# Rework of the seven-product down projection (weight sums by accumulating DMA, transposed product form, deferred combine, DRAM accumulation) and retuning of the first modulation phase

A Trainium2 kernel in Tile, reviewed for correctness before it was run.

## The reference

~~~python
import math
import jax, jax.numpy as jnp
from jax import lax
import numpy as np
D_MODEL = 2048
BATCH = 1
SEQ = 512
DEPTH = 1
HEAD_DIM = 128
N_HEADS_SB = 8
N_HEADS_DSA = 8
N_IDX_HEADS = 16
IDX_DIM = 64
TOPK_MAX = 256
D_FF = 5632
CONV_WIDTH = 3
N_BUCKETS = 32
MAX_DISTANCE = 128
Q_BLOCK = 128
EPS = 1e-6
W_SB = N_HEADS_SB * HEAD_DIM
W_DSA = N_HEADS_DSA * HEAD_DIM
IN_SIZES = (W_SB, W_SB, W_SB, W_DSA, W_DSA, W_DSA,
            N_IDX_HEADS * IDX_DIM, IDX_DIM, N_IDX_HEADS, D_MODEL, D_MODEL)
P_IN = 3 * W_SB + 3 * W_DSA + N_IDX_HEADS * IDX_DIM + IDX_DIM + N_IDX_HEADS + 2 * D_MODEL
kernel_name = 'hybrid_stickbreak_dsa_convffn_block'
def rms_norm(x, g):
    xf = x.astype(jnp.float32)
    y = xf * lax.rsqrt(jnp.mean(xf * xf, axis=-1, keepdims=True) + EPS)
    return (y * g.astype(jnp.float32)).astype(x.dtype)
def modulate(h, shift, scale):
    return h * (1.0 + scale[:, None, :]) + shift[:, None, :]
def split_columns(z):
    cuts, acc = [], 0
    for s in IN_SIZES[:-1]:
        acc += s
        cuts.append(acc)
    return jnp.split(z, cuts, axis=-1)
def rel_bucket(dist):
    n = jnp.maximum(dist, 0)
    max_exact = N_BUCKETS // 2
    nf = jnp.maximum(n, 1).astype(jnp.float32)
    large = max_exact + (jnp.log(nf / max_exact) / math.log(MAX_DISTANCE / max_exact)
                         * (N_BUCKETS - max_exact)).astype(jnp.int32)
    large = jnp.minimum(large, N_BUCKETS - 1)
    return jnp.where(n < max_exact, n, large)
def stick_breaking_attention(q, k, v):
    B, S, H, Dh = q.shape
    n_blk = S // Q_BLOCK
    kf = k.astype(jnp.float32)
    vf = v.astype(jnp.float32)
    key_pos = jnp.arange(S)
    scale = HEAD_DIM ** -0.5
    def block(i):
        start = i * Q_BLOCK
        qb = lax.dynamic_slice_in_dim(q, start, Q_BLOCK, axis=1).astype(jnp.float32)
        z = jnp.einsum('bqhd,bshd->bhqs', qb, kf) * scale
        q_pos = start + jnp.arange(Q_BLOCK)
        causal = key_pos[None, :] < q_pos[:, None]
        log_beta = jax.nn.log_sigmoid(z)
        log_keep = jnp.where(causal, jax.nn.log_sigmoid(-z), 0.0)
        suffix = lax.cumsum(log_keep, axis=3, reverse=True) - log_keep
        a = jnp.where(causal, jnp.exp(log_beta + suffix), 0.0)
        return jnp.einsum('bhqs,bshd->bqhd', a, vf)
    out = lax.map(block, jnp.arange(n_blk))
    return out.transpose(1, 0, 2, 3, 4).reshape(B, S, H * Dh).astype(q.dtype)
def indexer_sparse_attention(q, k, v, q_idx, k_idx, w_idx, rel_bias):
    B, S, H, Dh = q.shape
    n_blk = S // Q_BLOCK
    n_sel = min(TOPK_MAX, S // 4)
    kf = k.astype(jnp.float32)
    vf = v.astype(jnp.float32)
    kif = k_idx.astype(jnp.float32)
    key_pos = jnp.arange(S)
    scale = HEAD_DIM ** -0.5
    idx_scale = IDX_DIM ** -0.5
    gather = jax.vmap(lambda arr, ix: arr[ix])
    def block(i):
        start = i * Q_BLOCK
        q_pos = start + jnp.arange(Q_BLOCK)
        qi = lax.dynamic_slice_in_dim(q_idx, start, Q_BLOCK, axis=1).astype(jnp.float32)
        wi = lax.dynamic_slice_in_dim(w_idx, start, Q_BLOCK, axis=1).astype(jnp.float32)
        per_head = jax.nn.relu(jnp.einsum('bqhd,bsd->bqhs', qi, kif) * idx_scale)
        score = jnp.einsum('bqh,bqhs->bqs', wi, per_head)
        causal = key_pos[None, :] <= q_pos[:, None]
        score = jnp.where(causal[None], score, -jnp.inf)
        _, sel = lax.top_k(score, n_sel)
        valid = sel <= q_pos[None, :, None]
        k_sel = gather(kf, sel)
        v_sel = gather(vf, sel)
        qb = lax.dynamic_slice_in_dim(q, start, Q_BLOCK, axis=1).astype(jnp.float32)
        logits = jnp.einsum('bqhd,bqkhd->bhqk', qb, k_sel) * scale
        bias = rel_bias.astype(jnp.float32)[rel_bucket(q_pos[None, :, None] - sel)]
        logits = logits + bias.transpose(0, 3, 1, 2)
        logits = jnp.where(valid[:, None], logits, -jnp.inf)
        p = jax.nn.softmax(logits, axis=-1)
        return jnp.einsum('bhqk,bqkhd->bqhd', p, v_sel)
    out = lax.map(block, jnp.arange(n_blk))
    return out.transpose(1, 0, 2, 3, 4).reshape(B, S, H * Dh).astype(q.dtype)
def causal_dwconv(a, w, b):
    S = a.shape[1]
    ap = jnp.pad(a, ((0, 0), (CONV_WIDTH - 1, 0), (0, 0)))
    y = b
    for j in range(CONV_WIDTH):
        y = y + ap[:, j:j + S, :] * w[j]
    return y
def setup_inputs(seed: int = 0) -> dict:
    key = jax.random.key(seed)
    ks = jax.random.split(key, 20)
    f32 = jnp.float32
    def nrm(k, shape, fan_in):
        return jax.random.normal(k, shape, f32) * fan_in ** -0.5
    return {
        'x': jax.random.normal(ks[0], (BATCH, SEQ, D_MODEL), f32),
        'c': jax.random.normal(ks[1], (BATCH, D_MODEL), f32),
        'w_ada': 0.5 * nrm(ks[2], (DEPTH, D_MODEL, 6 * D_MODEL), D_MODEL),
        'b_ada': 0.01 * jax.random.normal(ks[3], (DEPTH, 6 * D_MODEL), f32),
        'g_mix': 1.0 + 0.05 * jax.random.normal(ks[4], (DEPTH, D_MODEL), f32),
        'w_in': nrm(ks[5], (DEPTH, D_MODEL, P_IN), D_MODEL),
        'w_o_sb': nrm(ks[6], (DEPTH, W_SB, D_MODEL), W_SB),
        'w_o_dsa': nrm(ks[7], (DEPTH, W_DSA, D_MODEL), W_DSA),
        'w_out': nrm(ks[8], (DEPTH, D_MODEL, D_MODEL), D_MODEL),
        'rel_bias': 0.5 * jax.random.normal(ks[9], (N_BUCKETS, N_HEADS_DSA), f32),
        'g_ffn': 1.0 + 0.05 * jax.random.normal(ks[10], (DEPTH, D_MODEL), f32),
        'w_gate': nrm(ks[11], (DEPTH, D_MODEL, D_FF), D_MODEL),
        'w_up': nrm(ks[12], (DEPTH, D_MODEL, D_FF), D_MODEL),
        'conv_w': nrm(ks[13], (DEPTH, CONV_WIDTH, D_FF), CONV_WIDTH),
        'conv_b': 0.01 * jax.random.normal(ks[14], (DEPTH, D_FF), f32),
        'w_down': nrm(ks[15], (DEPTH, D_FF, D_MODEL), D_FF),
        'g_final': 1.0 + 0.05 * jax.random.normal(ks[16], (D_MODEL,), f32),
    }
def reference(x, c, w_ada, b_ada, g_mix, w_in, w_o_sb, w_o_dsa, w_out, rel_bias,
              g_ffn, w_gate, w_up, conv_w, conv_b, w_down, g_final):
    B, S, _ = x.shape
    c_act = jax.nn.silu(c)
    for l in range(DEPTH):
        mod = c_act @ w_ada[l] + b_ada[l]
        sh1, sc1, gt1, sh2, sc2, gt2 = jnp.split(mod, 6, axis=-1)
        h = modulate(rms_norm(x, g_mix[l]), sh1, sc1)
        z = h @ w_in[l]
        (q_sb, k_sb, v_sb, q_ds, k_ds, v_ds, q_ix, k_ix, w_ix,
         gate_sb, gate_ds) = split_columns(z)
        hs = (B, S, N_HEADS_SB, HEAD_DIM)
        hd = (B, S, N_HEADS_DSA, HEAD_DIM)
        o_sb = stick_breaking_attention(q_sb.reshape(hs), k_sb.reshape(hs), v_sb.reshape(hs))
        o_ds = indexer_sparse_attention(
            q_ds.reshape(hd), k_ds.reshape(hd), v_ds.reshape(hd),
            q_ix.reshape(B, S, N_IDX_HEADS, IDX_DIM), k_ix,
            w_ix * (N_IDX_HEADS ** -0.5), rel_bias)
        merged = (jax.nn.sigmoid(gate_sb) * (o_sb @ w_o_sb[l])
                  + jax.nn.sigmoid(gate_ds) * (o_ds @ w_o_dsa[l]))
        x = x + gt1[:, None, :] * (merged @ w_out[l])
        h = modulate(rms_norm(x, g_ffn[l]), sh2, sc2)
        a = causal_dwconv(h @ w_gate[l], conv_w[l], conv_b[l])
        y = (jax.nn.silu(a) * (h @ w_up[l])) @ w_down[l]
        x = x + gt2[:, None, :] * y
    return rms_norm(x, g_final)
_drawn_inputs = setup_inputs
def setup_inputs(seed=0):
    import zlib
    import numpy as np
    out = dict(_drawn_inputs(seed))
    spreads = {}
    factors = {'b_ada': 5.336, 'g_mix': 5.743, 'rel_bias': 4.001, 'g_ffn': 3.661, 'conv_b': 25.533}
    for name, (base, spread) in spreads.items():
        noise = np.random.default_rng([zlib.crc32(name.encode()), seed]).standard_normal(out[name].shape)
        drawn = base * np.exp(spread * noise) if base else spread * noise
        out[name] = __import__('jax').numpy.asarray(drawn.astype(out[name].dtype))
    for name, factor in factors.items():
        out[name] = (out[name] * factor).astype(out[name].dtype)
    return out
~~~

## The kernel before

This version passed the check below.

Parts that the change does not touch are left out, as marked.

~~~python
import math
from contextlib import ExitStack
import numpy as np
import concourse.bass as bass
import concourse.tile as tile
from concourse import mybir
from concourse._compat import with_exitstack
from concourse.masks import make_identity
F32 = mybir.dt.float32
F32R = mybir.dt.float32r
AF = mybir.ActivationFunctionType
OP = mybir.AluOpType
S = 512
D = 2048
KT = D // 128
TT = S // 128
HD = 128
NH = 8
NIX = 16
DIX = 64
NSEL = 128
DFF = 5632
FT = DFF // 128
NB = 32
EPS = 1e-6
C_QSB, C_KSB, C_VSB = 0, 1024, 2048
C_QDS, C_KDS, C_VDS = 3072, 4096, 5120
C_QIX, C_KIX, C_GSB, C_GDS = 6144, 7168, 7248, 9296
SH1, SC1, GT1, SH2, SC2, GT2 = range(6)
FILL = -3.3e38
CAUSAL = -3.0e38
NEG = -1.0e30
TAB = 640
NSLOT = 65
AHEAD = 20
LEAD = 10
AHEAD = 10
OF = 2
SP0 = 22
ORD = (0,2,1,3)
GR = (1,2,2,2,2,2,2,2,1)
PLAIN = 4
DELAY = 3
IXY = 8
R0 = 1
R1 = 8
RT = 4
PD = 6
TKS = 0
TKN = 2
C0 = 2
RM = 1
ROOM = 3
ROOM2 = 5
DSF = 8
OP1 = 0
PW = 0
MPE = 'vvv'
MPF = 'vvv'
MPN = 3
DSK = 4
OSE = 'pppp'
MSE = 'vvvv'
PM = 'pppppv'
R1N = 4
HF = 1
SUP = 'vppp'
SUP1 = 'pppp'
SCE = 'vp'
S1E = 'pp'
HA = 2
CH = (8,8,6)
PA = 2
PB = 2
YE = 'vvppn'
FR = 1
NS2 = 3
LC = 8
LC1 = 5
ADP = 'vvvvvvvvvvvvvvvv'
RF0 = 4
CAPS = (0,0,0,0,1,1,1,2,2,3,4,4,5,6,7,8)
PK = 10
SC0 = 4
LS = 8
L0 = 1
# ... lines 87 to 96 left out
def block_kernel(ctx, tc, x, c, w_ada, b_ada, g_mix, w_in, w_o_sb, w_o_dsa, w_out, rel_bias,
# ... lines 98 to 101 left out
    def pool(name, bufs, space=None):
        kw = {} if space is None else {"space": space}
        return ctx.enter_context(tc.tile_pool(name=name, bufs=bufs, **kw))
# ... lines 105 to 112 left out
    def T(dt=F32):
        return slots.tile([128, 512], dt, tag="slot", name="slot")
    def ps():
        return psum.tile([128, 512], F32, tag="ps", name="ps")
    def dump(name, ap):
        if dbg is not None:
            dbg(name, ap)
    steps = []
    units, raws, summed_, parts, at = [], [], [], [], [0]
    def U(w, k0, nk, c0, nn, fn, early=False):
        steps.append(((w, k0, nk, c0, nn, early), fn))
        units.append(steps[-1][0])
    def US(w, k0, c0, fn):
        steps.append(((w, k0, 4, c0, 256, "seven"), fn))
        units.append(steps[-1][0])
    def UR(w, k0, c0, fn):
        steps.append(((w, k0, 2, c0, 512, "right"), fn))
        units.append(steps[-1][0])
    def F(fn):
        steps.append((None, fn))
    front, back, side, rate = [], [], [], [1, 1]
    credit = [0]
    def advance(q, n=1):
        while q and n > 0:
            try:
                next(q[0])
                n -= 1
            except StopIteration:
                q.pop(0)
    def drain(q):
        while q:
            advance(q)
    def seven_blocks(r, kind):
        q = 2 if kind == "seven" else 1
        return r.rearrange("p (q b c) -> p q b c", q=q, b=8)
    def load(spec):
        w, k0, nk, c0, nn, kind = spec
        raw = wraw.tile([128, 2048], F32, tag="raw", name="raw")
        if kind in ("seven", "right"):
            q = 2 if kind == "seven" else 1
            for i in range(q):
                k = 128 * (k0 + 2 * i)
                o = 2048 // q * i + 1024 // q
                nc.sync.dma_start(raw[:, o:o + 1024 // q].rearrange("p (k n) -> p k n", n=nn),
                                  w[k:k + 256, c0:c0 + nn].rearrange("(k p) n -> p k n", p=128))
            return raw
        r = raw[:, 0:nk * nn]
        cols = c0 if isinstance(c0, tuple) else (c0,)
        m = nn // len(cols)
        for i, c in enumerate(cols):
            nc.sync.dma_start(r.rearrange("p (k n) -> p k n", n=nn)[:, :, m * i:m * (i + 1)],
                              w[128 * k0:128 * (k0 + nk), c:c + m].rearrange("(k p) n -> p k n", p=128))
        return r
    def sums_of(r, spec):
        kind = spec[5]
        if kind not in ("seven", "right"):
            return
        b = seven_blocks(r, kind)
        n, c = b.shape[1], b.shape[3]
        shared = b[:, :, 7:8].to_broadcast([128, n, 2, c])
        if kind == "seven":
            nc.vector.tensor_add(b[:, :, 2:4], b[:, :, 5:7], shared)
            nc.vector.tensor_add(b[:, :, 1], b[:, :, 3], b[:, :, 5])
            nc.vector.tensor_add(b[:, :, 0], b[:, :, 4], b[:, :, 1])
        else:
            nc.vector.tensor_sub(b[:, :, 2:4], shared, b[:, :, 5:7])
            nc.vector.tensor_sub(b[:, :, 1], b[:, :, 5], b[:, :, 3])
            nc.vector.tensor_sub(b[:, :, 0], b[:, :, 4], b[:, :, 1])
    def convert(r, spec):
        nn, kind = spec[4], spec[5]
        h = wsp.tile([128, 1792], F32R, tag="wh", name="wh")
        l = wsp.tile([128, 1792], F32R, tag="wl", name="wl")
        if kind in ("seven", "right"):
            b = seven_blocks(r, kind)
            n, c = b.shape[1], b.shape[3]
            f = b[:, :, 0:7].rearrange("p q b c -> p q (b c)")
            hf = h.rearrange("p (q f) -> p q f", q=n)
            nc.scalar.copy(hf, f)
            nc.vector.tensor_sub(l.rearrange("p (q f) -> p q f", q=n), f, hf.bitcast(F32))
            return tuple(v.rearrange("p (q b c) -> p q b c", q=n, b=7) for v in (h, l))
        h, l = h[:, 0:r.shape[1]], l[:, 0:r.shape[1]]
        nc.scalar.copy(h, r)
        (nc.gpsimd if kind else nc.vector).tensor_sub(l, r, h.bitcast(F32))
        return h.rearrange("p (k n) -> p k n", n=nn), l.rearrange("p (k n) -> p k n", n=nn)
    def ahead():
        def loads(n):
            while len(raws) < min(n, len(units)):
                raws.append(load(units[len(raws)]))
        def sums(n):
            while len(summed_) < min(n, len(units)):
                k = len(summed_)
                sums_of(raws[k], units[k])
                summed_.append(k)
        while len(parts) < min(at[0] + 3, len(units)):
            n = len(parts)
            loads(n + 3)
            sums(n + 2)
            parts.append(convert(raws[n], units[n]))
            raws[n] = None
    def run():
        for spec, fn in steps:
            if spec is None:
                fn()
                continue
            ahead()
            fn(*parts[at[0]])
            parts[at[0]] = None
            at[0] += 1
            advance(front, rate[1])
            advance(side)
            credit[0] += rate[0]
            advance(back, int(credit[0]))
            credit[0] -= int(credit[0])
    xn = [[T() for _ in range(4)] for _ in range(TT)]
    rows = T()[:, 0:128]
    cv = const.tile([128, KT], F32, name="cv")
# ... lines 229 to 235 left out
    GROUPS = [(sum(GR[:i]), sum(GR[:i + 1])) for i in range(len(GR))]
# ... lines 237 to 240 left out
    def first_load(n):
        while len(first_raw) < min(n, len(first_cols)):
            k0, k1, k, nk = first_cols[len(first_raw)]
            raw = T().rearrange("p (k v n) -> p k v n", k=nk, v=2)
            for i in range(nk):
                nc.sync.dma_start(raw[:, i], wav2[:, k + i, SH1:SC1 + 1, 128 * k0:128 * k1])
            first_raw.append(raw)
    first_load(8)
    ident = const.tile([128, 128], F32, name="ident")
    make_identity(nc, ident)
    ones = const.tile([128, 128], F32, name="ones")
# ... lines 252 to 259 left out
    ones_r = const.tile([128, 128], F32R, name="ones_r")
    nc.vector.tensor_copy(ones_r, cst[:, 0:128])
    tri_r = const.tile([128, 128], F32R, name="tri_r")
    nc.vector.tensor_copy(tri_r, cst[:, 128:256])
    past_r = const.tile([128, 128], F32R, name="past_r")
    nc.vector.tensor_copy(past_r, cst[:, 256:384])
    ident_r = const.tile([128, 128], F32R, name="ident_r")
    nc.vector.tensor_copy(ident_r, ident)
    mask = const.tile([128, 1280], F32, name="mask")
# ... lines 269 to 272 left out
    c_act = const.tile([128, KT], F32, name="c_act")
    nc.scalar.activation(c_act, cv, AF.Silu)
    vecs = const.tile([128, 128], F32, name="vecs")
    pv = ps()
    nc.tensor.transpose(pv[:, 0:128], rows, ident)
    nc.vector.tensor_copy(vecs, pv[:, 0:128])
    def mm3(o, sh, sl, mh, ml, start, stop, skip=False):
        nc.tensor.matmul(o, lhsT=sh, rhs=mh, start=start, stop=False, skip_group_check=skip)
        nc.tensor.matmul(o, lhsT=sh, rhs=ml, start=False, stop=False, skip_group_check=skip)
        nc.tensor.matmul(o, lhsT=sl, rhs=mh, start=False, stop=stop, skip_group_check=skip)
    def proj_t(w, c0, nt, acts, done, k0=0, k1=KT, width=128, early=False, before=None):
        st = {}
        def go(h, l, kk, nk):
            if kk == k0:
                st["b"] = [ps() for _ in range(nt)]
            for k in range(kk, kk + nk):
                ah, al = acts[k]
                for n in range(nt):
                    c = slice(n * width, (n + 1) * width)
                    mm3(st["b"][n][0:width, :], h[:, k - kk, c], l[:, k - kk, c], ah, al, k == k0, k == k1 - 1)
            if kk + nk == k1:
                done(st["b"])
        for kk in range(k0, k1, 4):
            nk = min(4, k1 - kk)
            if before is not None:
                F(lambda kk=kk: before(kk))
            U(w, kk, nk, c0, nt * width, lambda h, l, kk=kk, nk=nk: go(h, l, kk, nk), early)
    def proj_n(w, c0, acts, done):
        st = {}
        def go(h, l, kk):
            if kk == 0:
                st["b"] = [ps() for _ in range(2)]
            for k in range(kk, kk + 4):
                ah, al = acts[k]
                for t in range(TT):
                    s = slice(128 * t, 128 * (t + 1))
                    o = st["b"][t // 2][:, 256 * (t % 2):256 * (t % 2) + 256]
                    mm3(o, ah[:, s], al[:, s], h[:, k - kk, :], l[:, k - kk, :], k == 0 and t % 2 == 0, k == KT - 1 and t % 2 == 1, True)
            if kk + 4 == KT:
                done(st["b"])
        for kk in range(0, KT, 4):
            U(w, kk, 4, c0, 256, lambda h, l, kk=kk: go(h, l, kk))
    PRODUCTS = {"L": ((6, 0), (4, 1), (0, 2), (5, 6), (2, 3), (1, 4), (3, 5)),
                "R": ((0, 6), (1, 4), (6, 5), (2, 0), (3, 3), (4, 1), (5, 2))}
    ROOMS = (6, 0, 5, 2, 3, 1, 4)
    def room_of(banks, i):
        return banks[i // 2][:, 256 * (i % 2):256 * (i % 2) + 256]
    def right_sums(f0, f1, engines="ppvv"):
        t12, t34 = T(), T()
        a, b = slice(0, 256), slice(256, 512)
        e1, e3, e2, e4 = (nc.gpsimd if e == "p" else nc.vector for e in engines)
        e1.tensor_sub(t12[:, a], f1[:, b], f1[:, a])
        e3.tensor_sub(t34[:, a], f0[:, b], f1[:, b])
# ... lines 326 to 328 left out
    def right_parts(f0, f1, t12, t34, put, engines="vvv"):
        a, b = slice(0, 256), slice(256, 512)
        one = T(F32R)
        nc.scalar.copy(one[:, a], f1[:, a])
        nc.vector.tensor_sub(one[:, b], f1[:, a], one[:, a].bitcast(F32))
        res = [(one[:, a], one[:, b])]
        for t, e in zip((f0, t12, t34), engines):
            h, l = T(F32R), T(F32R)
            nc.scalar.copy(h, t)
            (nc.gpsimd if e == "p" else nc.vector).tensor_sub(l, t, h.bitcast(F32))
            res += [(h[:, a], l[:, a]), (h[:, b], l[:, b])]
        put.append(res)
    def right_factors(f0, f1, put):
        right_parts(f0, f1, *right_sums(f0, f1), put)
    def seven_products(banks, left, right, first, last, form="L"):
        for i, (a, b) in enumerate(PRODUCTS[form]):
            mm3(room_of(banks, ROOMS[i]), *left(a), *right[b], first and i < 4, last and i in (0, 4, 5, 6), True)
    def plain_products(banks, h, l, act, last):
        ah, al = act
        for i, u, t in ((0, 0, 0), (5, 0, 1), (2, 1, 0), (7, 1, 1)):
            c, s = slice(128 * u, 128 * u + 128), slice(256 * t, 256 * t + 256)
            mm3(room_of(banks, i), h[:, c], l[:, c], ah[:, s], al[:, s], False, last, True)
    def combine(banks, each=None, mixed=False, form="L"):
        c0, c1, w = T(), T(), T()
        a, b = slice(0, 256), slice(256, 512)
        def two(x):
            return x.rearrange("p (u c) -> p u c", u=2)
        def twice(x):
            return x[:, None, :].to_broadcast([128, 2, 256])
        nc.scalar.copy(w[:, a], banks[3][:, a])
        nc.vector.tensor_add(two(c0), two(banks[0]), twice(w[:, a]))
        nc.vector.tensor_add(w[:, b], banks[2][:, a], c0[:, b])
        if form == "L":
            nc.vector.tensor_sub(c0[:, b], c0[:, b], banks[1][:, b])
        else:
            nc.vector.tensor_add(c0[:, b], banks[1][:, b], c0[:, b])
        nc.vector.tensor_add(c0[:, b], banks[2][:, b], c0[:, b])
        if each is not None:
            each(0, c0)
        (nc.vector.tensor_sub if form == "L" else nc.vector.tensor_add)(two(c1), two(banks[1]), twice(w[:, b]))
        if mixed:
            nc.vector.tensor_add(c1[:, b], banks[3][:, b], c1[:, b])
        if each is not None:
            each(1, c1)
        return c0, c1
    def proj_seven(ws, factors, before=None, k1=KT, plain=None, k2=None):
        st = [None] * len(ws)
        k2 = k1 if k2 is None else k2
        def go(h, l, i, k0):
            if k0 == 0:
                st[i] = [ps() for _ in range(4)]
            for q in range(2):
# ... lines 381 to 389 left out
        for k0 in range(0, k1, 4):
            if before is not None:
                F(lambda k0=k0: before(k0))
            for i, (w, c0, _) in enumerate(ws):
                if k0 < k2:
                    US(w, k0, c0, lambda h, l, i=i, k0=k0: go(h, l, i, k0))
# ... lines 396 to 408 left out
    modv = const.tile([128, 96], F32, name="modv")
    def adas():
        todo = [(v, 512 * g, k) for v in (GT1, SC2, SH2, GT2) for g in range(4) for k in range(KT)]
        raw, ends = [], []
        def get(n):
            while len(raw) < min(n, len(todo)):
                v, c0, k = todo[len(raw)]
# ... lines 416 to 436 left out
    def gate2_rows(c0, acc):
# ... lines 438 to 445 left out
        gt2_d.append(dram.tile([128, 512], F32, name=f"gt2_{len(gt2_d)}"))
# ... lines 447 to 455 left out
    smix = const.tile([128, KT], F32, name="smix")
    sffn = const.tile([128, KT], F32, name="sffn")
    def rstd_of(ssq, n):
        m = small.tile([128, n], F32, tag="rs", name="rs_m")
        nc.vector.tensor_scalar(m, ssq, 1.0 / D, EPS, op0=OP.mult, op1=OP.add)
        sq = small.tile([128, n], F32, tag="rs", name="rs_q")
        nc.scalar.activation(sq, m, AF.Sqrt)
        y = small.tile([128, n], F32, tag="rs", name="rs_y")
        nc.vector.reciprocal(y, sq)
        u = small.tile([128, n], F32, tag="rs", name="rs_u")
# ... lines 466 to 468 left out
        r = small.tile([128, n], F32, tag="rs", name="rs_r")
        nc.vector.tensor_mul(r, y, u)
        return r
    def spread(r, both=False):
        pb = ps()
        for t in range(TT):
# ... lines 475 to 482 left out
    def modulate(tiles, rb, put):
        us = {}
        def first(i):
            src, s, _ = tiles[i]
            us[i] = T()
            nc.vector.scalar_tensor_tensor(us[i], src, s, rb, op0=OP.mult, op1=OP.mult)
        first(0)
        for i, (_, _, sh) in enumerate(tiles):
# ... lines 491 to 498 left out
            else:
                nc.vector.scalar_tensor_tensor(l, u, sh, h.bitcast(F32), op0=OP.add, op1=OP.subtract)
            put.append((h, l))
    hT, xT, xr, xT_d = [], [], [], []
    rb1 = []
    modv2 = modv[:, 0:2 * KT].rearrange("p (v a) -> p v a", v=2)
    def first_norm():
        nc.scalar.preload_act_table_set("sqrt_and_others")
        ssq = const.tile([128, TT, 4], F32, name="ssq")
        for g in range(4):
# ... lines 509 to 511 left out
            if g == 3:
                ss1 = const.tile([128, TT], F32, name="ss1")
                nc.vector.tensor_reduce(out=ss1, in_=ssq, op=OP.add, axis=mybir.AxisListType.X)
                r1 = rstd_of(ss1, TT)
            for d in range(4 * g, 4 * g + 4):
# ... lines 517 to 522 left out
                else:
                    nc.scalar.copy(xT[d], pt)
        xn.clear()
        rb1.append(spread(r1))
    def scaled(d1):
        for d in range(len(xr), min(d1, KT)):
            xr.append(T())
            nc.vector.tensor_mul(xr[d], xT[d], rb1[0])
    fin, seen = [], [0]
    ON_PE = (1, 4, 6)
    def on_pe(p, a, c, first=False, last=False):
        w = a.shape[2] // 128
        for j in range(2 * w):
            nc.tensor.matmul(p[:, j:j + 1], lhsT=a[:, j // w, 128 * (j % w):128 * (j % w + 1)], rhs=c,
                             start=first and j == 0, stop=last, skip_group_check=True)
    def first_ada():
        for n, (k0, k1, k, nk) in enumerate(first_cols):
            first_load(n + min(AHEAD, 22 - len(hT)))
            w = k1 - k0
            if k == 0:
                acc, p, first = None, ps(), True
            for i in range(nk):
                a = first_raw[n][:, i]
                c = c_act[:, k + i:k + i + 1]
                if k + i < PK if k0 == 0 else (k + i) % 8 in ON_PE:
                    on_pe(p, a, c, first)
                    first = False
                elif acc is None:
                    acc = T()[:, 0:256 * w].rearrange("p (v n) -> p v n", v=2)
                    nc.vector.tensor_scalar(acc, a, c, None, op0=OP.mult)
                else:
                    nc.vector.scalar_tensor_tensor(acc, a, c, acc, op0=OP.mult, op1=OP.add)
            first_raw[n] = None
            if k + nk == KT:
                fin.append((p, acc, first))
                p = acc = None
            seen[0] += 1
            yield
    def hidden(k0, k1):
        while not fin:
            advance(back)
        p, acc, first = fin.pop(0)
        while late:
            evac(*late.pop())
        n = k1 - k0
        on_pe(p, acc, ones[:, 0:1], first, True)
        nc.vector.tensor_add(modv2[:, :, k0:k1], p[:, 0:2 * n].rearrange("p (v a) -> p v a", v=2),
                             vecs[:, 0:2 * KT].rearrange("p (v a) -> p v a", v=2)[:, :, k0:k1])
        nc.vector.scalar_tensor_tensor(smix[:, k0:k1], modv[:, SC1 * KT + k0:SC1 * KT + k1], 1.0,
                                       vecs[:, 96 + k0:96 + k1], op0=OP.add, op1=OP.mult)
        for d in range(k0, k1):
            s, b = smix[:, d:d + 1], modv[:, SH1 * KT + d:SH1 * KT + d + 1]
            h, l, u = T(F32R), T(F32R), xr[d]
            nc.scalar.activation(h, u, AF.Identity, scale=s, bias=b)
            if d == 0:
                y = T()
                nc.vector.tensor_scalar(y, u, s, b, op0=OP.mult, op1=OP.add)
                u = y
            else:
# ... lines 582 to 590 left out
    FIRST = [(C_QIX, 512, [(2, 256, 128, False), (3, 384, 128, False), (0, 0, 128, True), (1, 128, 128, True)]),
# ... lines 592 to 595 left out
    FIRST = [FIRST[i] for i in ORD]
# ... lines 597 to 603 left out
    def first_go(h, l, gi, tiles):
        k0, k1 = GROUPS[gi]
        for key, off, w, stay in tiles:
            if not stay:
                p = ps()[0:w, :]
            elif gi == 0:
# ... lines 610 to 612 left out
            for k in range(k0, k1):
                mm3(p, h[:, k - k0, off:off + w], l[:, k - k0, off:off + w], *hT[k],
                    k == 0 if stay else k == k0, k == KT - 1 if stay else k == k1 - 1)
            if late:
                evac(*late.pop())
            if not stay:
                late.append((key, p, gi, w))
            paced(gi)
    def spill(d1):
        for d in range(len(xT_d), min(d1, len(xr))):
            xT_d.append(dram.tile([128, 512], F32, name=f"xT{d}"))
# ... lines 624 to 626 left out
    def paced(gi):
        if gi + 1 == len(GROUPS):
            return
        steps_of[gi] = steps_of.get(gi, 0) + 1
        goal = base[gi + 1] + LEAD + steps_of[gi] * (base[gi + 2] - base[gi + 1]) // sum(len(f[2]) for f in FIRST)
        if len(hT) < GROUPS[gi + 1][1]:
            goal = min(goal, base[gi + 2])
        while seen[0] < min(goal, base[-1]):
            advance(back)
    base = [sum(16 // (2 // (b - a)) for a, b in GROUPS[:g]) for g in range(len(GROUPS) + 1)]
    def start():
        nonlocal rate
        rate[0] = 0
        while len(raws) < 3:
            raws.append(load(units[len(raws)]))
        first_load(16)
        first_norm()
        ahead()
        scaled(SC0)
        back.append(first_ada())
        hidden(*GROUPS[0])
        hidden_rest_()
    F(start)
    for gi, (k0, k1) in enumerate(GROUPS):
        for i, (c0, nn, tiles) in enumerate(FIRST):
            if i == len(FIRST) - OF and gi + 1 < len(GROUPS):
                F(lambda g=gi + 1: hidden(*GROUPS[g]))
            if i == len(FIRST) - OF2:
                F(hidden_rest_)
            U(w_in, k0, k1 - k0, c0, nn, lambda h, l, gi=gi, tiles=tiles: first_go(h, l, gi, tiles))
            F(lambda d=k1 + 4: scaled(d))
            F(lambda d=4 * gi + i - SP0: spill(d))
    def first_end():
        rate[0] = 1
        while late:
            evac(*late.pop())
        spill(KT)
    F(first_end)
    ix = {}
    def indexer():
        qix = [None] * 8
        for n in (0, 1, 4, 5, "kw", 2, 3):
            if n == 2:
                yield
            if n == "kw":
                pk = part.pop(n)
                kih, kil = T(F32R), T(F32R)
                for r in (0, 64):
                    nc.scalar.copy(kih[r:r + 64, :], pk[0:64, :])
                    nc.vector.tensor_sub(kil[r:r + 64, :], pk[0:64, :], kih[0:64, :].bitcast(F32))
                wix = T()[0:16, :]
# ... lines 678 to 689 left out
        wq = const.tile([128, TT, NIX], F32, name="wq")
# ... lines 691 to 721 left out
    def top_keys(i, score):
        n = 128 * (i + 1)
        for k in range(NSEL // 8):
            m8 = small.tile([128, 8], F32, tag="m8", name="m8")
# ... lines 726 to 733 left out
    def distances():
        rb_s = const.tile([NB, NH], F32, name="rb_s")
        nc.sync.dma_start(rb_s, rel_bias)
        rev_d = dram.tile([NH, TAB], F32, name="rev_d")
# ... lines 738 to 751 left out
        for hd in range(NH):
            sk = dram.tile([128, TAB + 1], F32, name=f"skew{hd}")
# ... lines 754 to 761 left out
    WIDTH = (512, 512, 256)
# ... lines 763 to 769 left out
    def pv_mm(v, ah, al):
# ... lines 771 to 776 left out
        od = dram.tile([128, 512], F32, name=f"o{len(o_d)}")
# ... lines 778 to 820 left out
    def ds_head(q, k, v, hd):
# ... lines 822 to 833 left out
        for i in range(TT):
# ... lines 835 to 839 left out
            mx = small.tile([128, 1], F32, tag="sm", name="mx")
            nc.vector.tensor_tensor_reduce(out=bm, in0=p[:, 0:n], in1=bm, scale=1.0, scalar=CAUSAL,
                                           op0=OP.add, op1=OP.max, accum_out=mx)
            nx = small.tile([128, 1], F32, tag="sm", name="nx")
            nc.vector.tensor_scalar(nx, mx, -1.0, None, op0=OP.mult)
            sm = small.tile([128, 1], F32, tag="sm", name="sum")
            nc.scalar.activation(bm, bm, AF.Exp, bias=nx, accum_out=sm)
            sums.append(sm)
        for i, sm in enumerate(sums):
            bm = seg(bms, 3 - i)
            rc = small.tile([128, 1], F32, tag="sm", name="rc")
# ... lines 851 to 894 left out
    def gate_done(tiles, n):
        for u, p in enumerate(tiles):
            t = T()
            nc.scalar.activation(t, p, AF.Sigmoid)
            sg_d[n + u] = dram.tile([128, 512], F32, name=f"sg{n + u}")
# ... lines 900 to 937 left out
    def head_outputs(n0):
        raw = []
        def get():
            if len(raw) < NH:
                raw.append(T())
# ... lines 943 to 1015 left out
    KEEP = 12
# ... lines 1017 to 1024 left out
    def out_rest(ys, xt, n0):
# ... lines 1026 to 1028 left out
        for d, y in enumerate(ys, n0):
# ... lines 1030 to 1035 left out
            if d < KEEP:
                x1T_d.append(dram.tile([128, 512], F32, name=f"x1T{d}"))
# ... lines 1038 to 1040 left out
    def out_last(banks):
# ... lines 1042 to 1044 left out
        rows(3)
        def each(u, y):
            residual(y, last_xt[u], KT - 2 + u)
            sqs.append(T())
# ... lines 1049 to 1076 left out
    cvec = const.tile([128, 176], F32, name="cvec")
    def row_copies():
# ... lines 1079 to 1087 left out
        def copies(k, copy=nc.scalar.copy):
            for p, n, t in pend[0:k]:
                a = T()
                copy(a, p)
                x1_d[t, n] = dram.tile([128, 512], F32, name=f"x1_{t}_{n}")
# ... lines 1093 to 1095 left out
    def second_norm(pb, rows, copies):
        def sums(i):
            for t in range(TT):
                nc.tensor.matmul(pb[:, TT * i + t:TT * i + t + 1], lhsT=sqs[i][:, 128 * t:128 * (t + 1)], rhs=ones[:, 0:1], start=True, stop=True)
# ... lines 1100 to 1108 left out
        ss2 = const.tile([128, TT], F32, name="ss2")
# ... lines 1110 to 1184 left out
    def gate_up(f0):
# ... lines 1186 to 1191 left out
        def gated(ups):
# ... lines 1193 to 1196 left out
            for u, t in enumerate(ts):
                g_d[f0 + u] = dram.tile([128, 512], F32, name=f"g{f0 + u}")
# ... lines 1199 to 1207 left out
    proj_seven(ffn[0], h2, h2_ahead)
    for n, (g, u) in enumerate(ffn[1:-2]):
        proj_seven([g], h2)
        proj_seven([u], h2)
# ... lines 1212 to 1220 left out
    ssf = const.tile([128, TT, 4], F32, name="ssf")
    gfb, gt2b, x1n = [], [], {}
    HOLD = 3
    def residuals(n, early=True):
        gt2b.append(T())
        nc.sync.dma_start(gt2b[n], gt2_d[n])
        gfb.append(T())
        nc.sync.dma_start(gfb[n], rows_of(g_final[512 * n:512 * (n + 1)]))
        for t in range(TT):
            s = T()
            nc.sync.dma_start(s, sum_d[1, t, n])
            x1n[t, n] = T()
            nc.sync.dma_start(x1n[t, n], x1_d[t, n])
            yield
            if early:
                nc.vector.tensor_mul(s, s, gt2b[n])
                nc.gpsimd.tensor_add(x1n[t, n], x1n[t, n], s)
            else:
                sums_n[t, n] = s
    sums_n = {}
    def finish(t):
        part = small.tile([128, 1], F32, tag="sm", name="part")
        nc.vector.tensor_reduce(out=part, in_=ssf[:, t, 0:3], op=OP.add, axis=mybir.AxisListType.X)
        nc.vector.tensor_scalar(part, part, 1.0 / D, EPS, op0=OP.mult, op1=OP.add)
        yield
        last = ssf[:, t, 3:4]
        sq = small.tile([128, 1], F32, tag="sm", name="sq")
        nc.scalar.activation(sq, last, AF.Sqrt, scale=1.0 / D, bias=part)
        m = small.tile([128, 1], F32, tag="sm", name="m")
        nc.vector.scalar_tensor_tensor(m, last, 1.0 / D, part, op0=OP.mult, op1=OP.add)
        r = small.tile([128, 1], F32, tag="sm", name="r")
        nc.vector.reciprocal(r, sq)
        nc.vector.scalar_tensor_tensor(m, r, m, r, op0=OP.mult, op1=OP.mult)
        nc.vector.tensor_scalar(m, m, -0.5, 1.5, op0=OP.mult, op1=OP.add)
        nc.vector.tensor_mul(r, r, m)
        for n in (3, 0, 2, 1):
            y = acc[t, n]
            if n == 3:
                nc.vector.scalar_tensor_tensor(y, y, r, gfb[n], op0=OP.mult, op1=OP.mult)
            elif n == 1 and t == TT - 1:
                nc.vector.tensor_scalar(y, y, r, None, op0=OP.mult)
            else:
# ... lines 1263 to 1265 left out
    def y_done(p, t, n):
        acc[t, n] = T()
        nc.vector.tensor_mul(acc[t, n], p, gt2b[n])
    def y_parts(ys, n):
        def on(e):
            return nc.gpsimd if e == "p" else nc.vector
        def sums(t, y):
            acc[t, n] = y
            on(YE[0]).tensor_add(y, y, sums_n.pop((t, n)))
        def gated(t, y):
            on(YE[1]).tensor_mul(y, y, gt2b[n])
        def added(t, y):
            on(YE[2]).tensor_add(y, y, x1n.pop((t, n)))
        def squares(t, y):
            junk = T()
            nc.scalar.activation(junk, y, AF.Square, accum_out=ssf[:, t, n:n + 1])
        def scaled(t, y):
            on(YE[3]).tensor_mul(y, y, gfb[n])
        ops = (sums, gated, added, squares, scaled)
        for k in range(len(ops) + 1):
            if k > 0 or YE[4] == "y":
                yield
            for p in (1, 0):
                if 0 <= k - p < len(ops):
                    for t in (2 * p, 2 * p + 1):
                        ops[k - p](t, ys[t])
        yield
    def y_rest(t, n):
        a = acc[t, n]
        (nc.vector if n > 2 else nc.gpsimd).tensor_add(a, a, x1n.pop((t, n)))
        junk = T()
        nc.scalar.activation(junk, a, AF.Square, accum_out=ssf[:, t, n:n + 1])
        if n < 3:
            nc.gpsimd.tensor_mul(a, a, gfb[n])
    CHUNKS = [(sum(CH[:i]), sum(CH[:i + 1])) for i in range(len(CH))]
    NP = sum(CH)
    lf, left_gen, sum_d = [], [], {}
    def left_factors():
        raw, sums = [], []
        def get():
            if len(raw) < NP:
                raw.append((T(), T()))
                for u in range(2):
                    nc.sync.dma_start(raw[-1][u], g_d[2 * len(raw) - 2 + u])
        def add():
            m = len(sums)
            if m == NP:
                return
            g0, g1 = (g.rearrange("k (p s c) -> k p s c", p=2, s=2) for g in raw[m])
            a11, a21, a12, a22 = g1[:, :, 0], g1[:, :, 1], g0[:, :, 0], g0[:, :, 1]
            s12, s34 = T(), T()
            s1, s2, s3, s4 = (v[:, 256 * i:256 * (i + 1)].rearrange("k (p c) -> k p c", p=2) for v in (s12, s34) for i in range(2))
            nc.gpsimd.tensor_sub(s3, a21, a11)
            nc.gpsimd.tensor_add(s2, a22, s3)
            nc.gpsimd.tensor_sub(s4, a12, s2)
            nc.gpsimd.tensor_add(s1, a21, a22)
            sums.append((s12, s34))
        starts, ends_ = [c[0] for c in CHUNKS], [c[1] for c in CHUNKS]
        for m in range(NP):
            if m in starts:
                get()
                get()
                yield
                add()
                yield
            g0, g1 = raw[m]
            one = T(F32R).rearrange("k (v p c) -> k v p c", v=2, p=2)
            a11 = g1.rearrange("k (p s c) -> k p s c", p=2, s=2)[:, :, 0]
            nc.scalar.copy(one[:, 0], a11)
            nc.vector.tensor_sub(one[:, 1], a11, one[:, 0].bitcast(F32))
            hl = []
            for v in (g0,) + sums[m]:
                hl.append((T(F32R), T(F32R)))
                nc.scalar.copy(hl[-1][0], v)
                nc.vector.tensor_sub(hl[-1][1], v, hl[-1][0].bitcast(F32))
            raw[m] = None
            if m + 2 not in ends_ and m + 1 not in ends_:
                get()
            if m + 1 not in ends_:
                add()
            res = []
            for p in range(2):
                f = [(one[:, 0, p], one[:, 1, p])]
                f += [tuple(v[:, 256 * p + 128 * i:256 * p + 128 * (i + 1)] for v in hl[0]) for i in range(2)]
                for x in hl[1:]:
                    f += [tuple(v[:, 256 * i + 128 * p:256 * i + 128 * (p + 1)] for v in x) for i in range(2)]
                res.append(f)
            lf.append(res)
            yield
    def left_ahead(n):
        while len(lf) < min(n, NP):
            next(left_gen[0])
    N2 = NS2
    LASTN = (3, 3, N2 - 1)
    def down_chunk(i, n):
        m0, m1 = CHUNKS[i]
        st = {}
        def summed(p, u, y):
            t = 2 * p + u
            if i > 0:
                nc.gpsimd.tensor_add(y, y, st[t])
            sum_d[i, t, n] = dram.tile([128, 512], F32, name=f"sum{i}_{t}_{n}")
            nc.sync.dma_start(sum_d[i, t, n], y)
        def go(h, l, m):
            if m == m0:
                st["b"] = [[ps() for _ in range(4)] for _ in range(2)]
            left_ahead(m + 1)
            if i == 2 and m == m0:
                back.append(residuals(n, False))
            if m == m1 - 1 and i == 1:
                for t in range(TT):
                    st[t] = T()
                    nc.sync.dma_start(st[t], sum_d[i - 1, t, n])
            right = [(h[:, 0, b], l[:, 0, b]) for b in range(7)]
            for p in range(2):
                banks = st["b"][p]
                seven_products(banks, lambda a: lf[m][p][a], right, m == m0, m == m1 - 1, "R")
                if m < m1 - 1:
                    continue
                if i < 2:
                    combine(banks, lambda u, y, p=p: summed(p, u, y), form="R")
                else:
                    st["y"] = st.get("y", ()) + combine(banks, form="R")
                    if p == 1:
                        front.append(y_parts(st["y"], n))
            gone = m + 1 if n == LASTN[i] else m0
            if i < 2 and n == 3 and m < m0 + 2:
                next(left_gen[0])
            elif len(lf) < min(m + LC1, gone + LC, m1 if n < LASTN[i] else NP):
                left_ahead(len(lf) + 1)
        for m in range(m0, m1):
            if i == 2 and n == N2 - 1:
                F(lambda m=m: plain_ahead(m - m0))
            UR(w_down, 2 * m, 512 * n, lambda h, l, m=m: go(h, l, m))
# ... lines 1400 to 1403 left out
    def g_ahead(n):
        for f in range(F0, min(n + 3, FT)):
            if f not in graw:
                graw[f] = T()
                nc.sync.dma_start(graw[f], g_d[f])
        for f in range(F0, min(n + 1, FT)):
            if f not in gsp:
                gsp[f] = split(graw[f])
    banks = {}
    held, last = [], []
    PN = range(N2, 4)
    STEP = 2 // len(PN)
    def down(h, l, f):
        g_ahead(f + STEP + 1)
        if f == F0:
            for n in PN:
                back.append(residuals(n))
                for t in range(TT):
                    banks[t, n] = ps()
# ... lines 1423 to 1451 left out
_INS = ['x', 'c', 'w_ada', 'b_ada', 'g_mix', 'w_in', 'w_o_sb', 'w_o_dsa', 'w_out', 'rel_bias', 'g_ffn',
        'w_gate', 'w_up', 'conv_w', 'conv_b', 'w_down', 'g_final']
def kernel(**inputs):
# ... lines 1455 to 1459 left out
    args = [nc.dram_tensor(n, a.shape, mybir.dt.from_np(a.dtype), kind="ExternalInput").ap() for n, a in arrays.items()]
    args.append(nc.dram_tensor("out_0_dram", (1, S, D), F32, kind="ExternalOutput").ap())
# ... lines 1462 to 1466 left out
~~~

## The change

The down projection now uses the transpose of the seven-product form that the other projections use, so both weight kinds need the same block sums. For the down weights, two of those sums are made during the load by accumulating DMAs. PSUM is emptied by plain ScalarE copies, and the combination runs later from SBUF through the `front` queue. Chunk 1's partial results are added to chunk 0's in DRAM by an accumulating DMA, several GpSimd element-wise ops move to VectorE, and the start phase is repaced with fewer modulation products on the PE.

~~~diff
--- before.py
+++ after.py
@@ -71,9 +71,9 @@
 HA = 2
 CH = (8,8,6)
 PA = 2
 PB = 2
-YE = 'vvppn'
+YE = 'vvvvn'
 FR = 1
 NS2 = 3
 LC = 8
 LC1 = 5
@@ -147,15 +147,23 @@
         return r.rearrange("p (q b c) -> p q b c", q=q, b=8)
     def load(spec):
         w, k0, nk, c0, nn, kind = spec
         raw = wraw.tile([128, 2048], F32, tag="raw", name="raw")
-        if kind in ("seven", "right"):
-            q = 2 if kind == "seven" else 1
-            for i in range(q):
+        if kind == "seven":
+            for i in range(2):
                 k = 128 * (k0 + 2 * i)
-                o = 2048 // q * i + 1024 // q
-                nc.sync.dma_start(raw[:, o:o + 1024 // q].rearrange("p (k n) -> p k n", n=nn),
+                nc.sync.dma_start(raw[:, 1024 * i + 512:1024 * (i + 1)].rearrange("p (k n) -> p k n", n=nn),
                                   w[k:k + 256, c0:c0 + nn].rearrange("(k p) n -> p k n", p=128))
+            return raw
+        if kind == "right":
+            b = seven_blocks(raw, kind)[:, 0]
+            wb = w[128 * k0:128 * (k0 + 2), c0:c0 + nn].rearrange("(k p) (u c) -> p k u c", p=128, u=2)
+            for u in range(2):
+                nc.sync.dma_start(b[:, 2 + u], wb[:, 1, 1])
+            nc.sync.dma_start(b[:, 4:6], wb[:, 0])
+            nc.sync.dma_start(b[:, 6], wb[:, 1, 0])
+            for u in range(2):
+                nc.gpsimd.dma_start(b[:, 2 + u], wb[:, u, 1 - u], accum_op=OP.add)
             return raw
         r = raw[:, 0:nk * nn]
         cols = c0 if isinstance(c0, tuple) else (c0,)
         m = nn // len(cols)
@@ -167,18 +175,12 @@
         kind = spec[5]
         if kind not in ("seven", "right"):
             return
         b = seven_blocks(r, kind)
-        n, c = b.shape[1], b.shape[3]
-        shared = b[:, :, 7:8].to_broadcast([128, n, 2, c])
         if kind == "seven":
-            nc.vector.tensor_add(b[:, :, 2:4], b[:, :, 5:7], shared)
-            nc.vector.tensor_add(b[:, :, 1], b[:, :, 3], b[:, :, 5])
-            nc.vector.tensor_add(b[:, :, 0], b[:, :, 4], b[:, :, 1])
-        else:
-            nc.vector.tensor_sub(b[:, :, 2:4], shared, b[:, :, 5:7])
-            nc.vector.tensor_sub(b[:, :, 1], b[:, :, 5], b[:, :, 3])
-            nc.vector.tensor_sub(b[:, :, 0], b[:, :, 4], b[:, :, 1])
+            nc.vector.tensor_add(b[:, :, 2:4], b[:, :, 5:7], b[:, :, 7:8].to_broadcast([128, 2, 2, 128]))
+        nc.vector.tensor_add(b[:, :, 1], b[:, :, 3], b[:, :, 5])
+        nc.vector.tensor_add(b[:, :, 0], b[:, :, 4], b[:, :, 1])
     def convert(r, spec):
         nn, kind = spec[4], spec[5]
         h = wsp.tile([128, 1792], F32R, tag="wh", name="wh")
         l = wsp.tile([128, 1792], F32R, tag="wl", name="wl")
@@ -205,11 +207,12 @@
                 summed_.append(k)
         while len(parts) < min(at[0] + 3, len(units)):
             n = len(parts)
             loads(n + 3)
-            sums(n + 2)
+            sums(n + 1 if units[n][5] == "right" else n + 2)
             parts.append(convert(raws[n], units[n]))
             raws[n] = None
+            sums(n + 2)
     def run():
         for spec, fn in steps:
             if spec is None:
                 fn()
@@ -311,11 +314,11 @@
             if kk + 4 == KT:
                 done(st["b"])
         for kk in range(0, KT, 4):
             U(w, kk, 4, c0, 256, lambda h, l, kk=kk: go(h, l, kk))
-    PRODUCTS = {"L": ((6, 0), (4, 1), (0, 2), (5, 6), (2, 3), (1, 4), (3, 5)),
-                "R": ((0, 6), (1, 4), (6, 5), (2, 0), (3, 3), (4, 1), (5, 2))}
-    ROOMS = (6, 0, 5, 2, 3, 1, 4)
+    PRODUCTS = {"L": ((6, 0), (4, 1), (0, 2), (5, 6), (2, 3), (1, 4), (3, 5))}
+    PRODUCTS["R"] = tuple((b, a) for a, b in PRODUCTS["L"])
+    ROOMS = {"L": (6, 0, 5, 2, 3, 1, 4), "R": (6, 0, 5, 1, 3, 2, 4)}
     def room_of(banks, i):
         return banks[i // 2][:, 256 * (i % 2):256 * (i % 2) + 256]
     def right_sums(f0, f1, engines="ppvv"):
         t12, t34 = T(), T()
@@ -340,16 +343,18 @@
         put.append(res)
     def right_factors(f0, f1, put):
         right_parts(f0, f1, *right_sums(f0, f1), put)
     def seven_products(banks, left, right, first, last, form="L"):
+        of_bank = [r // 2 for r in ROOMS[form]]
         for i, (a, b) in enumerate(PRODUCTS[form]):
-            mm3(room_of(banks, ROOMS[i]), *left(a), *right[b], first and i < 4, last and i in (0, 4, 5, 6), True)
+            mm3(room_of(banks, ROOMS[form][i]), *left(a), *right[b], first and of_bank[i] not in of_bank[:i],
+                last and of_bank[i] not in of_bank[i + 1:], True)
     def plain_products(banks, h, l, act, last):
         ah, al = act
         for i, u, t in ((0, 0, 0), (5, 0, 1), (2, 1, 0), (7, 1, 1)):
             c, s = slice(128 * u, 128 * u + 128), slice(256 * t, 256 * t + 256)
             mm3(room_of(banks, i), h[:, c], l[:, c], ah[:, s], al[:, s], False, last, True)
-    def combine(banks, each=None, mixed=False, form="L"):
+    def combine(banks, each=None, mixed=False):
         c0, c1, w = T(), T(), T()
         a, b = slice(0, 256), slice(256, 512)
         def two(x):
             return x.rearrange("p (u c) -> p u c", u=2)
@@ -357,21 +362,33 @@
             return x[:, None, :].to_broadcast([128, 2, 256])
         nc.scalar.copy(w[:, a], banks[3][:, a])
         nc.vector.tensor_add(two(c0), two(banks[0]), twice(w[:, a]))
         nc.vector.tensor_add(w[:, b], banks[2][:, a], c0[:, b])
-        if form == "L":
-            nc.vector.tensor_sub(c0[:, b], c0[:, b], banks[1][:, b])
-        else:
-            nc.vector.tensor_add(c0[:, b], banks[1][:, b], c0[:, b])
+        nc.vector.tensor_sub(c0[:, b], c0[:, b], banks[1][:, b])
         nc.vector.tensor_add(c0[:, b], banks[2][:, b], c0[:, b])
         if each is not None:
             each(0, c0)
-        (nc.vector.tensor_sub if form == "L" else nc.vector.tensor_add)(two(c1), two(banks[1]), twice(w[:, b]))
+        nc.vector.tensor_sub(two(c1), two(banks[1]), twice(w[:, b]))
         if mixed:
             nc.vector.tensor_add(c1[:, b], banks[3][:, b], c1[:, b])
         if each is not None:
             each(1, c1)
         return c0, c1
+    def leave(banks):
+        res = [T() for _ in range(4)]
+        for i in (3, 0, 2, 1):
+            n = 256 if i == 3 else 512
+            nc.scalar.copy(res[i][:, 0:n], banks[i][:, 0:n])
+        return res
+    def combine_right(y0, y1, v, w):
+        a, b = slice(0, 256), slice(256, 512)
+        nc.vector.tensor_add(y1[:, a], y1[:, a], w[:, a])
+        nc.vector.tensor_add(v[:, a], v[:, a], y1[:, a])
+        nc.vector.tensor_add(y0[:, a], y0[:, a], w[:, a])
+        nc.vector.tensor_sub(y0[:, b], y0[:, b], v[:, a])
+        nc.vector.tensor_sub(y1[:, a], y1[:, a], y1[:, b])
+        nc.vector.tensor_add(y1[:, a], y1[:, a], v[:, b])
+        nc.vector.tensor_sub(y1[:, b], y1[:, b], v[:, a])
     def proj_seven(ws, factors, before=None, k1=KT, plain=None, k2=None):
         st = [None] * len(ws)
         k2 = k1 if k2 is None else k2
         def go(h, l, i, k0):
@@ -528,9 +545,9 @@
         for d in range(len(xr), min(d1, KT)):
             xr.append(T())
             nc.vector.tensor_mul(xr[d], xT[d], rb1[0])
     fin, seen = [], [0]
-    ON_PE = (1, 4, 6)
+    ON_PE = (4,)
     def on_pe(p, a, c, first=False, last=False):
         w = a.shape[2] // 128
         for j in range(2 * w):
             nc.tensor.matmul(p[:, j:j + 1], lhsT=a[:, j // w, 128 * (j % w):128 * (j % w + 1)], rhs=c,
@@ -543,9 +560,9 @@
                 acc, p, first = None, ps(), True
             for i in range(nk):
                 a = first_raw[n][:, i]
                 c = c_act[:, k + i:k + i + 1]
-                if k + i < PK if k0 == 0 else (k + i) % 8 in ON_PE:
+                if k + i < PK if k0 == 0 else k0 > 1 and (k + i) % 8 in ON_PE:
                     on_pe(p, a, c, first)
                     first = False
                 elif acc is None:
                     acc = T()[:, 0:256 * w].rearrange("p (v n) -> p v n", v=2)
@@ -630,21 +647,24 @@
         steps_of[gi] = steps_of.get(gi, 0) + 1
         goal = base[gi + 1] + LEAD + steps_of[gi] * (base[gi + 2] - base[gi + 1]) // sum(len(f[2]) for f in FIRST)
         if len(hT) < GROUPS[gi + 1][1]:
             goal = min(goal, base[gi + 2])
-        while seen[0] < min(goal, base[-1]):
-            advance(back)
+        for _ in range(3):
+            if seen[0] < min(goal, base[-1]):
+                advance(back)
     base = [sum(16 // (2 // (b - a)) for a, b in GROUPS[:g]) for g in range(len(GROUPS) + 1)]
     def start():
         nonlocal rate
         rate[0] = 0
         while len(raws) < 3:
             raws.append(load(units[len(raws)]))
         first_load(16)
         first_norm()
+        scaled(1)
+        back.append(first_ada())
+        while not fin:
+            advance(back)
         ahead()
-        scaled(SC0)
-        back.append(first_ada())
         hidden(*GROUPS[0])
         hidden_rest_()
     F(start)
     for gi, (k0, k1) in enumerate(GROUPS):
@@ -1227,15 +1247,15 @@
         gfb.append(T())
         nc.sync.dma_start(gfb[n], rows_of(g_final[512 * n:512 * (n + 1)]))
         for t in range(TT):
             s = T()
-            nc.sync.dma_start(s, sum_d[1, t, n])
+            nc.sync.dma_start(s, sum_d[t, n])
             x1n[t, n] = T()
             nc.sync.dma_start(x1n[t, n], x1_d[t, n])
             yield
             if early:
                 nc.vector.tensor_mul(s, s, gt2b[n])
-                nc.gpsimd.tensor_add(x1n[t, n], x1n[t, n], s)
+                nc.vector.tensor_add(x1n[t, n], x1n[t, n], s)
             else:
                 sums_n[t, n] = s
     sums_n = {}
     def finish(t):
@@ -1291,9 +1311,9 @@
                         ops[k - p](t, ys[t])
         yield
     def y_rest(t, n):
         a = acc[t, n]
-        (nc.vector if n > 2 else nc.gpsimd).tensor_add(a, a, x1n.pop((t, n)))
+        nc.vector.tensor_add(a, a, x1n.pop((t, n)))
         junk = T()
         nc.scalar.activation(junk, a, AF.Square, accum_out=ssf[:, t, n:n + 1])
         if n < 3:
             nc.gpsimd.tensor_mul(a, a, gfb[n])
@@ -1313,13 +1333,13 @@
                 return
             g0, g1 = (g.rearrange("k (p s c) -> k p s c", p=2, s=2) for g in raw[m])
             a11, a21, a12, a22 = g1[:, :, 0], g1[:, :, 1], g0[:, :, 0], g0[:, :, 1]
             s12, s34 = T(), T()
-            s1, s2, s3, s4 = (v[:, 256 * i:256 * (i + 1)].rearrange("k (p c) -> k p c", p=2) for v in (s12, s34) for i in range(2))
-            nc.gpsimd.tensor_sub(s3, a21, a11)
-            nc.gpsimd.tensor_add(s2, a22, s3)
-            nc.gpsimd.tensor_sub(s4, a12, s2)
-            nc.gpsimd.tensor_add(s1, a21, a22)
+            t1, t2, t3, t4 = (v[:, 256 * i:256 * (i + 1)].rearrange("k (p c) -> k p c", p=2) for v in (s12, s34) for i in range(2))
+            nc.vector.tensor_sub(t1, a21, a11)
+            nc.vector.tensor_sub(t2, t1, a22)
+            nc.vector.tensor_sub(t3, a22, a21)
+            nc.vector.tensor_add(t4, a12, t2)
             sums.append((s12, s34))
         starts, ends_ = [c[0] for c in CHUNKS], [c[1] for c in CHUNKS]
         for m in range(NP):
             if m in starts:
@@ -1359,36 +1379,40 @@
     LASTN = (3, 3, N2 - 1)
     def down_chunk(i, n):
         m0, m1 = CHUNKS[i]
         st = {}
-        def summed(p, u, y):
-            t = 2 * p + u
-            if i > 0:
-                nc.gpsimd.tensor_add(y, y, st[t])
-            sum_d[i, t, n] = dram.tile([128, 512], F32, name=f"sum{i}_{t}_{n}")
-            nc.sync.dma_start(sum_d[i, t, n], y)
+        def summed():
+            for p in range(2):
+                e = st.pop(p)
+                combine_right(*e)
+                if i == 2:
+                    st["y"] = st.get("y", ()) + tuple(e[0:2])
+                    continue
+                for t, y in enumerate(e[0:2], 2 * p):
+                    if i == 0:
+                        sum_d[t, n] = dram.tile([128, 512], F32, name=f"sum_{t}_{n}")
+                        nc.sync.dma_start(sum_d[t, n], y)
+                    else:
+                        nc.gpsimd.dma_start(sum_d[t, n], y, accum_op=OP.add)
+                del e
+                yield
+            if i == 2:
+                yield from y_parts(st["y"], n)
         def go(h, l, m):
             if m == m0:
                 st["b"] = [[ps() for _ in range(4)] for _ in range(2)]
             left_ahead(m + 1)
             if i == 2 and m == m0:
                 back.append(residuals(n, False))
-            if m == m1 - 1 and i == 1:
-                for t in range(TT):
-                    st[t] = T()
-                    nc.sync.dma_start(st[t], sum_d[i - 1, t, n])
             right = [(h[:, 0, b], l[:, 0, b]) for b in range(7)]
             for p in range(2):
                 banks = st["b"][p]
                 seven_products(banks, lambda a: lf[m][p][a], right, m == m0, m == m1 - 1, "R")
-                if m < m1 - 1:
-                    continue
-                if i < 2:
-                    combine(banks, lambda u, y, p=p: summed(p, u, y), form="R")
-                else:
-                    st["y"] = st.get("y", ()) + combine(banks, form="R")
-                    if p == 1:
-                        front.append(y_parts(st["y"], n))
+                if m == m1 - 1:
+                    st[p] = leave(banks)
+                    st["b"][p] = banks = None
+            if m == m1 - 1:
+                front.append(summed())
             gone = m + 1 if n == LASTN[i] else m0
             if i < 2 and n == 3 and m < m0 + 2:
                 next(left_gen[0])
             elif len(lf) < min(m + LC1, gone + LC, m1 if n < LASTN[i] else NP):
~~~

## The check

The check is the build for the chip, then a run in the instruction-level simulator with its race detector on. The run must end, and the outputs must be finite and agree with the reference within bounds. The ways it can end:

A. it passes
B. a data race: two accesses to the same memory (SBUF, PSUM or DRAM) that nothing orders, a PSUM bank conflict among them
C. a semaphore race: a wait that different increments can meet, or an increment or clear that is not ordered with a wait and can change what the wait sees
D. deadlock or hang: instructions wait on each other for ever, whether the build finds the cycle, the simulator stops, or the run times out
E. NaN or inf turns up in an output or on the way
F. wrong values: finite, but they differ from the reference by more than the check allows
G. a read of memory that was never written or still holds another tile's data, or an access out of bounds
H. the build refuses the kernel: no space, an operand or instruction that the hardware rules do not allow, or a check of the builder such as low-precision accumulation
I. the chip stops the program with an error

## The review, before the run

**Algebra of the R form (highest risk).** Call the weight blocks x11, x12, x21, x22 (k block, column half).
- After `load` and `sums_of`, blocks 0 to 6 are Σ, x12+x21+x22, x12+x22, x21+x22, x11, x12, x21.
- The left factors 0 to 6 are g1s0, g0s0, g0s1, t1=g1s1−g1s0, t2=t1−g0s1, t3=g0s1−g1s1, t4=g0s0+t2.
- `PRODUCTS["R"]` gives P0=g1s0·x21, P1=g0s0·x11, P2=g0s1·Σ, P3=t4·x12, P4=t1·(x12+x22), P5=t2·(x12+x21+x22), P6=t3·(x21+x22).
- Rooms (6,0,5,1,3,2,4) give bank0=[P1|P3], bank1=[P5|P4], bank2=[P6|P2], bank3=[P0].
- `combine_right` yields y0=[P1+P0 | P3−(P6+P5+P0)] and y1=[P5+P0−P4+P2 | P4−(P6+P5+P0)].
- Expanded, y0's right half is g0s0·x12+g1s0·x22, and y1's left half is g0s1·x11+g1s1·x21. The other two halves also check. Signs and in-place order are right.

**PSUM flags.** For R the bank sequence is 3,0,2,0,1,1,2. `start` falls on products 0, 1, 2 and 4, the first in each bank, and `stop` on 0, 3, 5 and 6. The second room of a bank meets cleared bits and overwrites, as the Trainium skill's "PSUM — Partial Sum Buffer" describes. For L the computed flags equal the old `i < 4` and `(0, 4, 5, 6)`. Room 7 is never written in R, and `leave` copies only 256 columns of bank 3.

**Accumulating loads.** `b[:, 2]` and `b[:, 3]` are first written with x22 from the sync queue, then gain x12 and x21 from GpSimd. Destination overlap orders the second write after the first across queues. GpSimd is the issuer that accumulation needs ("DMA: Bandwidth & Descriptors"), and everything is F32. Block 7 is now unwritten for "right", but the sums read only 1, 3, 4 and 5, and `convert` reads 0:7.

**DRAM accumulation.** `sum_d[t, n]` is written in chunk 0, accumulated in chunk 1 and read in `residuals`. Each stage is traced long after the one before. Chunk 1, n=3 finishes one step into chunk 2, before `residuals(3)` is queued. Tracked DRAM tiles order all three.

**`front` timing.** For i<2 the generator needs two advances and the next chunk has at least six steps. For i=2 both combines and the first `y_parts` stage run in the advance after m=21. At one back advance per step, `residuals(n, False)`, queued at m=16, has filled `sums_n` after m=20. `y_parts` takes six advances, and the next generator arrives as it ends.

**Slots (65).** In chunks 0 and 1, eight factor sets × 7 = 56, plus 8 from `leave`, gives 64. At (2, 1, 21) there are 42 factors + 4 finished tiles + 10 residual tiles + 8 = 64. This is tight. If a hidden tile pushed it over, the p=0 combine needs no new slot and could free two. At n=2 the factors drain as m advances.

**Weight pipeline.** `loads(n + 3)` precedes `sums(n + 2)`, so no sum touches a missing raw tile. Moving the second sum after `convert` only reorders it.

**Start phase.** `hidden(0,1)` needs only `xr[0]`, which `scaled(1)` supplies. `scaled(5)` runs before `hidden(1,3)`. `while not fin` ends after eight entries. For k0==1 no product goes to the PE early, so `first` stays true and the closing `on_pe` opens the bank. Capping `paced` at three advances only lowers run-ahead, and `hidden` still forces completion.

**Numerics.** Sums stay F32 and factors keep the high/low split. A different rounding of the modulation could move a near-tied top-k pick, but at the same scale as before.

**Least trust:** the accumulating DMAs in `load`, since they add read-modify-write traffic on a second queue inside a deep prefetch. Slot headroom comes next.

Chances: A 0.84, B 0.03, C 0.01, D 0.04, E 0.01, F 0.03, G 0.01, H 0.02, I 0.01.

Forecast: A

## The result

The version passed the check. It also gave the right result on a Trainium2 chip.

## Which parts matter

Each of these was run through the same check:

- the change without its part at lines 75 to 180 (from `YE = 'vvppn'`) of the kernel before: gave wrong values ("output 0 (1, 512, 2048): relative error 1.117e+00 (under 2e-2 is asked for); farthest at (0, 104, 891): -13.832855224609375 for 3.5377142429351807")

## Why

**Weight sums and product form agree.** `PRODUCTS["R"] = tuple((b, a) for a, b in PRODUCTS["L"])` needs right blocks made of sums. With x11, x12 the column halves of the first k block and x21, x22 those of the second, the new `load` copies x22 into blocks 2 and 3. `nc.gpsimd.dma_start(b[:, 2 + u], wb[:, u, 1 - u], accum_op=OP.add)` then adds x12 and x21. `sums_of` forms block 1 = x12+x21+x22 and block 0 = all four.

The run without the part at lines 75 to 180 decides this. It keeps the old subtractions, so block 2 is x22−x12, block 3 is x22−x21, and blocks 1 and 0 are differences too. Four of the seven products then take wrong operands. That run gave a relative error of 1.117e+00. The part also holds the `YE` change, which only moves element-wise work between engines; the run does not separate the two, but four products with wrong operands are reason enough for wrong values.

**The combination is ordered in place.** With S = P6+P5+P0, the four outputs are P1+P0, P3−S, P5+P0−P4+P2 and P4−S. Expanding them gives the four wanted block products. `nc.vector.tensor_sub(y1[:, a], y1[:, a], y1[:, b])` must read P4 before the last line overwrites `y1[:, b]`, and it does. Swapping those lines would give finite wrong values (not run).

**PSUM start flags.** The rooms (6,0,5,1,3,2,4) visit banks 3,0,2,0,1,1,2. `first and of_bank[i] not in of_bank[:i]` opens each bank once, at products 0, 1, 2 and 4. The old `i < 4` would start product 3 in bank 0 after product 1. As the Trainium skill's "PSUM — Partial Sum Buffer" states, a start clears the written bits of the whole bank, so product 1's next trip would overwrite its partial sum. Bank 1 would get no start at all (not run).

**Accumulating DMAs.** Both kinds change bytes an earlier DMA wrote from another queue. In `load`, the x22 copies and the adds name the same blocks of one `raw` tile. In DRAM, `sum_d[t, n]` is written in chunk 0, accumulated in chunk 1 and read in `residuals`. Dependency tracking over these tiles makes each step wait for the one before. Without that wait an addition could be lost, as "DMA: Bandwidth & Descriptors" warns. The race detector found no such pair.

**GpSimd queue.** It carries both weight adds and `sum_d` adds. A weight add waits on copies issued before it in code, and a `sum_d` add waits on `combine_right`, which also comes before it. Each of these data waits points backwards in code order, so they close no cycle among themselves; waits for slots are a separate matter, and a deadlock over them is found when the kernel is built.

**`front` timing.** `residuals(n, False)` joins `back` at m=16 and stores its last `sums_n` entry at m=20 at one advance per step with nothing ahead of it. `y_parts` starts at m=21 and pops the entries for t=0 and 1 there; at one `front` advance per step it pops t=2 and 3 one step later. `front` advances before `back`, so the last entry could still be stored at m=21, but if it came a step after that, `sums_n.pop((t, n))` would fail while the kernel is built (not run).

**Start phase.** For k0==1 nothing goes to the PE early, so `first` stays true and the closing `on_pe` opens the bank. Of the `xr` tiles, `hidden(0, 1)` reads only `xr[0]`, which `scaled(1)` makes.

**Not settled.** One pass does not show how many slots were free at the tightest point, nor which of the pacing changes matter. No run isolates the DRAM accumulation, `leave` or the modulation changes.

## On a chip

The version also gave the right result on a Trainium2 chip, so the simulator pass is borne out for that run. The race detector found no unordered access beside the accumulating DMAs; the skill page on DMA says nothing holds the bytes between an accumulate's read and its write, so safety rests on completion waits, not on queue order. How the timing and the added GpSimd queue traffic behave over many runs is not shown.

## The review in hindsight

The forecast was right. The deciding step was to write out all seven blocks, factors and products and to expand `combine_right` against them ("Signs and in-place order are right"). That closed the place where a slip would have given finite wrong values, and the run without the load and sum part shows that those lines are tied to the new product form. Deriving the bank sequence "3,0,2,0,1,1,2" closed another risk, because the old flag rule would not have fitted the new rooms.

One gap is real. The review named the accumulating DMAs as the place of least trust but argued from overlap, issuer, dtype and tile tracking. It did not check that GpSimd's in-order queue, now shared by weight adds and `sum_d` adds, cannot block VectorE in a circle. Reading the code order of each data wait would have settled that part. Its slot count of 64 out of 65 was offered with a fallback; no run here confirms the count.

## What to carry to other kernels

When a bilinear product scheme is replaced by its transpose, check operand sums, product table, bank placement and final combination as one unit: expand every output symbolically, since leaving one piece in the old form gives finite wrong values. When products move to other PSUM banks, derive the start flag from the bank order, one start per bank and 32-partition quadrant written, on the first product there, instead of keeping an index bound. For an accumulating DMA, find the write it adds to, the read that follows and any other access to the same bytes, and make sure that completion waits order them all.
